# A change to a kernel

A Trainium2 kernel in raw Bass. Each change is traced through the code before it is run; then its result is given, and at the end why.

## The inputs

From the reference program:

~~~python
D_MODEL = 1024
BATCH = 1
SEQ = 256
DEPTH = 2
PLE_DIM = 256
NSA_HEADS = 8
NSA_HEAD_DIM = 64
NSA_GROUPS = 2
NSA_Q_PER_GROUP = NSA_HEADS // NSA_GROUPS
CMP_BLOCK = 32
CMP_STRIDE = 16
CMP_HIDDEN = 4 * NSA_HEAD_DIM
SLC_BLOCK = 64
N_SELECT = 16
WINDOW = 512
Q_BLOCK = 128
RET_HEADS = 4
RET_HEAD_DIM = 128
RET_CHUNK = 128
ROPE_BASE = 10000.0
D_FF = 4 * D_MODEL
EPS = 1e-6
MASK_VALUE = -1e30
FORCE_SCORE = 1e4
NSA_Q_W = NSA_HEADS * NSA_HEAD_DIM
NSA_KV_W = NSA_GROUPS * NSA_HEAD_DIM
NSA_GATE_W = 3 * NSA_HEADS
RET_W = RET_HEADS * RET_HEAD_DIM
IN_SPLITS = (NSA_Q_W, NSA_KV_W, NSA_KV_W, NSA_KV_W, NSA_KV_W, NSA_KV_W, NSA_KV_W, NSA_GATE_W,
             RET_W, RET_W, RET_W, RET_W, D_MODEL, D_MODEL)
D_IN = sum(IN_SPLITS)
N_META = 16
BLOCK = 128
PAD = BLOCK - N_META
ROPE_THETA = 10000.0
NORM_EPS = 1e-6
MASK_VALUE_2 = -1e30
MLA_HEADS = 8
MLA_Q_LORA = 256
MLA_KV_LORA = 128
MLA_NOPE = 64
MLA_ROPE = 32
MLA_V = 64
MLA_QK = MLA_NOPE + MLA_ROPE
SB_HEADS = 8
def setup_inputs(seed=0):
    out = dict(first_inputs(seed))
    for name, value in second_inputs(seed + 1).items():
        if name != "x":
            out[name + "_2"] = value
    return out
def setup_inputs(seed=0):
    import zlib
    import numpy as np
    out = dict(_drawn_inputs(seed))
    spreads = {}
    factors = {'nsa_q_norm': 4.635,
     'nsa_k_norm': 4.069,
     'cmp_pos_k': 8.0,
     'cmp_pos_v': 3.13,
     'norm_ple': 3.335,
     'ln1_g_2': 6.541,
     'mla_cq_norm_g_2': 8.0,
     'mla_ckv_norm_g_2': 8.0,
     'mla_q_norm_g_2': 8.0,
     'mla_k_norm_g_2': 8.0,
     'diff_q_norm_g_2': 8.0,
     'diff_k_norm_g_2': 8.0,
     'diff_lambda_2': 8.0,
     'diff_out_norm_g_2': 8.0,
     'gate_b_2': 8.0,
     'ln2_g_2': 3.762}
    for name, (base, spread) in spreads.items():
        noise = np.random.default_rng([zlib.crc32(name.encode()), seed]).standard_normal(out[name].shape)
        drawn = base * np.exp(spread * noise) if base else spread * noise
        out[name] = __import__('jax').numpy.asarray(drawn.astype(out[name].dtype))
    for name, factor in factors.items():
        out[name] = (out[name] * factor).astype(out[name].dtype)
    return out
~~~

## The kernel

This version passes the check below. Parts that the changes do not touch are left out, as marked.

~~~python
from contextlib import ExitStack
import numpy as np
import concourse.bass as bass
from concourse import mybir
ALU = mybir.AluOpType
ACT = mybir.ActivationFunctionType
F32 = mybir.dt.float32
F32R = mybir.dt.float32r
BF16 = mybir.dt.bfloat16
AX = mybir.AxisListType.X
D, DEPTH, SEQ, META = 1024, 2, 256, 16
KC = D // 128
TOK2 = SEQ + META
# ... lines 14 to 17 left out
ALL = slice(0, 128)
# ... lines 19 to 25 left out
SB_, TB_, YB_ = 3, 5, 7
def unit_columns(u):
    layer = max(n for n in range(LAYERS) if u >= FIRST_UNIT[n])
# ... lines 29 to 73 left out
        first = np.where(diff >= 0, np.exp(lg * np.maximum(diff, 0)), 0.0) * 128 ** -0.5
# ... lines 75 to 96 left out
    first, n1 = offsets(sizes(FIRST))
# ... lines 98 to 113 left out
    def __call__(self, event, by=1):
        assert event not in self.at, event
# ... lines 116 to 121 left out
    def wait_ge(self, signal, event):
        while event not in signal.at:
            yield
        self.wait_count(signal.sem, signal.at[event])
# ... lines 126 to 134 left out
class Signals:
    def __init__(self, semaphore):
        self.all = []
        def new(name):
            self.all.append(Signal(semaphore(name)))
            return self.all[-1]
# ... lines 141 to 146 left out
        self.product, self.norm_summed = new("product"), new("norm_summed")
        self.summed, self.turned, self.scored, self.applied = map(new, ("summed", "turned", "scored", "applied"))
        self.rotated, self.gate_turned, self.hidden_turned = map(new, ("rotated", "gate_turned", "hidden_turned"))
        self.pooled, self.suffixed = new("pooled"), new("suffixed")
        self.hi_made, self.evac_s, self.squared, self.h_hi, self.rs_made = map(
            new, ("hi_made", "evac_s", "squared", "h_hi", "rs_made"))
        self.rms_made, self.exped, self.copied_s, self.act_hi, self.sigmoid = map(
            new, ("rms_made", "exped", "copied_s", "act_hi", "sigmoid"))
        self.f_hi, self.cmp_s, self.logged = new("f_hi"), new("cmp_s"), new("logged")
        self.lo_made, self.evac_v, self.sums_v, self.h_lo, self.x_done = map(
            new, ("lo_made", "evac_v", "sums_v", "h_lo", "x_done"))
# ... lines 158 to 166 stand in the diff
    def __init__(self, nc, enter):
        self.nc, self.at = nc, self.BASE
        tables = const_tables()
# ... lines 170 to 174 left out
        self.lo = place("units_lo", NSPL, UNIT, dt=F32R)
# ... lines 176 to 178 left out
        self.sq = place("sq", 2, 512)
        self.tmp = place("tmp", 2, TOK2)
        self.sums = place("sums", TOK2)
# ... lines 182 to 187 left out
        stage = self.at
        self.merge = place("merge", 16, SEQ)
        begin = self.at
        self.w1 = [place(f"w1_{n}", 2, UNIT) for n in ("k", "v")]
        after = self.at
# ... lines 193 to 214 left out
        self.merged, self.gate2 = place("mq_or_merged", KC, TOK2), place("gate2", KC, TOK2)
# ... lines 216 to 220 left out
        after = self.at
        self.at = latents
        self.c_hi, self.c_lo = (place(f"c_{n}", 3, TOK2, dt=F32R) for n in ("hi", "lo"))
        assert self.at <= after
        self.at = after
        self.o, self.rn2, self.rot2 = place("o", 4, TOK2), place("rn2", 2, TOK2), place("rot2", 2, TOK2)
# ... lines 227 to 237 left out
        self.mq, self.c32 = self.merged, self.gate2[:, 0:3, :]
# ... lines 239 to 258 left out
    def param(self, layer, name, parts=ALL):
        a, n = (self.par1_at if layer < DEPTH else self.par2_at)[name]
        return self.params[layer][parts, a:a + n]
    def act(self, name, layer):
        pair = {"h": self.h, "h2": self.h2, "yn": (self.yn_hi, self.yn_lo), "yr": self.h,
                "mix": self.mix1 if layer < DEPTH else self.mix2, "f": self.f1 if layer < DEPTH else self.f,
                "p": self.p, "c": (self.c_hi, self.c_lo), "o": (self.o_hi, self.o_lo)}[name]
        return pair
    def gain(self, stage):
        what, layer = stage
# ... lines 269 to 275 left out
def layer_tokens(layer):
    return SEQ if layer < DEPTH else TOK2
def query_tokens(layer):
    return TOK2 if DEPTH <= layer < LAYERS - 1 else SEQ
def first_query(layer):
# ... lines 281 to 288 stand in the diff
        self.key, self.unit, self.act, self.evac, self.c, self.kcs, self.k0 = key, unit, act, evac, c, kcs, k0
        self.form, self.width, self.tail, self.start, self.stop = form, width, tail, start, stop
        self.stage, self.arg, self.by = stage, arg, by
        self.nt = layer_tokens(act[1]) if keys else query_tokens(act[1])
        self.bank = self.before = None
class Plan:
# ... lines 295 to 303 left out
    def take(self, slot):
        self.put(*slot)
        if slot[0] == "gate_end":
            _, layer, k = slot
            self.chunk(("in", layer + 1), k)
    def chunk(self, stage, k):
        self.put("chunk", stage, k)
        self.later.append(("chunk_lo", stage, k))
# ... lines 312 to 319 left out
        p.before = self.in_bank.get(p.bank)
# ... lines 321 to 323 left out
        before, self.later = self.later, []
# ... lines 325 to 334 left out
    def product(self, p, halves=(), deferred=(), ends=False):
# ... lines 336 to 349 left out
    def project(self, key, unit, act, evac, args, kcs=KC, columns=UNIT, width=128, fresh=False, early=False, deferred=None, **how):
# ... lines 351 to 362 left out
        for n, arg in enumerate(args):
# ... lines 364 to 390 left out
        stage = ("in", layer)
# ... lines 392 to 463 left out
        for _ in range(2 if len(self.w1_to_come) == 2 else 1):
# ... lines 465 to 486 left out
        for which in range(2):
# ... lines 488 to 502 left out
        stage = ("in", layer)
# ... lines 504 to 506 left out
        def normed(key, unit, name, first, factor=1.0, **how):
# ... lines 508 to 545 left out
        for branch in range(3):
# ... lines 547 to 583 left out
        for part in ("cq", "ckv"):
# ... lines 585 to 648 left out
        for _ in range(AHEAD):
# ... lines 650 to 654 left out
        for layer in range(DEPTH):
            self.first_layer(layer)
        for layer in range(DEPTH, LAYERS):
# ... lines 658 to 671 left out
def rope_first(layer, which, n):
    return first_query(layer) if which == "mq" or n < 2 else 0
def rope_operands(m, layer, which, n):
    first = rope_first(layer, which, n)
    if which == "mq":
        rows = slice(0, 96)
        return m.mq[:96, 2 * n:2 * n + 2, first:], rows, "ones", m.param(layer, "g_q", rows), m.rot_q
    v, gain, turned = ((m.dq, "g_dq", m.rot_dq), (m.dk, "g_dk", m.rot_dk))[n // 2]
    return v[:, 2 * (n % 2):2 * (n % 2) + 2, first:], ALL, "blk64", m.param(layer, gain), turned
# ... lines 681 to 684 left out
def wide(z, rows, first=0):
    return z[:, first:].unsqueeze(1).to_broadcast([rows.stop - rows.start, 2, TOK2 - first])
def tensor_program(nc, m, s, plan):
# ... lines 688 to 694 left out
    def wait_weights(u, low):
# ... lines 696 to 699 left out
    def wait_act(act, k, low):
        name, layer, of = act
        if name in ("h", "h2"):
            yield from pe.wait_ge(s.h_lo if low else s.h_hi, (of, k))
            if of == ("in", DEPTH):
                yield from pe.wait_ge(s.act_lo_p if low else s.act_hi, "meta")
# ... lines 706 to 712 stand in the diff
                yield from pe.wait_ge(s.act_lo_v if low else s.act_hi, ("o", layer, of, "meta"))
        elif name == "yn":
            for t in range(2):
# ... lines 716 to 722 stand in the diff
        for at, (part, k) in enumerate(passes):
            stationary, moving, chunk = sides(k, int(part == 1), int(part == 2))
            yield from wait_weights(u, part == 1)
            yield from wait_act(p.act, chunk, part == 2)
            i = matmul(out, stationary, moving, start=start and at == 0, stop=stop and at == len(passes) - 1,
                       skip_group_check=True)
        i.then_inc(*s.product(event))
    def weights(u, kcs, low):
        return (m.hi, m.lo)[low][:, u % NSPL, :unit_columns(u)].rearrange("p (k c) -> p k c", k=kcs)
    def product(p):
        layer, nt = p.act[1], p.nt
        pair = m.act(p.act[0], layer)
        width = pair[0].shape[2]
        u, cols = p.unit, slice(p.c * p.width, (p.c + 1) * p.width)
# ... lines 737 to 750 left out
    def ff2(p, kb, u):
        f, nt = m.act(*p.act[:2]), p.nt
        cols = slice(p.c * 128, (p.c + 1) * 128)
# ... lines 754 to 772 left out
        nt = tokens(stage)
# ... lines 774 to 779 left out
        for n, (a, _) in enumerate((TILES1 if stage[1] < DEPTH else TILES2) if stage[0] == "in" else ()):
# ... lines 781 to 784 left out
        event = ("nsa", layer, name)
# ... lines 786 to 827 left out
        for event in after_nsa(layer):
# ... lines 829 to 900 left out
        for which in range(2):
# ... lines 902 to 928 left out
    def latent_norm(layer, part):
        n = 2 if part == "cq" else 1
        yield from wait_free(TB_)
        yield from pe.wait_ge(s.squared, ("latent", layer, part))
        nt = query_tokens(layer) if part == "cq" else TOK2
        for k in range(n):
            i = matmul(ps[:, TB_, :nt], m.const("ones"), m.sq[:, k, :nt], start=k == 0, stop=k == n - 1)
        i.then_inc(*s.summed(("latent", layer, part)))
        free[TB_] = [(s.rms_made, ("latent", layer, part))]
# ... lines 938 to 945 left out
    def rope_norm(layer, which, n):
        v, rows, ones, _, turned = rope_operands(m, layer, which, n)
        event, nt = ("rope", layer, which, n), TOK2 - rope_first(layer, which, n)
        yield from wait_free(SB_, SB_ + 1)
        yield from pe.wait_ge(s.squared, event)
        for half in range(2):
            i = matmul(ps[rows, SB_ + half, :nt], m.const(ones, rows)[:, :rows.stop], m.sq[rows, half, :nt],
                       start=True, stop=True)
        i.then_inc(*s.summed(event))
        yield from wait_free(TB_, TB_ + 1)
        yield from pe.wait_ge(s.gains_p, layer)
        for half in range(2):
            i = matmul(ps[rows, TB_ + half, :nt], turned[rows, :rows.stop], v[:, half, :], start=True, stop=True)
        i.then_inc(*s.rotated(event))
        free[SB_] = free[SB_ + 1] = [(s.rms_made, event)]
        free[TB_] = free[TB_ + 1] = [(s.small_v, ("rope_sin", layer, which, n))]
    def key_norm(layer, n):
        rows = slice(0, 96)
# ... lines 964 to 976 left out
        query, key, _ = softmax_operands(name)
        event = (name, layer, k)
# ... lines 979 to 1003 left out
        e, _, _, width = softmax_memory(m, name)
        event, rows = (name, layer, k), TILES2[t][1]
# ... lines 1006 to 1023 left out
        _, pt, ptm, width = softmax_memory(m, name)
        _, _, value = softmax_operands(name)
        event, (q0, cols) = (name, layer, k), TILES2[t]
# ... lines 1027 to 1054 left out
        q0 = first_query(layer)
# ... lines 1056 to 1067 left out
        sp, spm, q0 = m.sp, m.spm, first_query(layer)
# ... lines 1069 to 1094 left out
        q0 = first_query(layer)
# ... lines 1096 to 1113 left out
        nt = query_tokens(layer)
        matmul(ps[:, TB_, :nt], m.const("ones"), m.sq[:, h % 2, :nt], start=True, stop=True).then_inc(*s.summed(("o", layer, h)))
        free[TB_] = [(s.rms_made, ("o", layer, h))]
    do = {"product": product, "ff2": ff2, "compress": compress, "norm_sum": norm_sum, "nsa_norm": nsa_norm, "nsa_gate": nsa_gate,
# ... lines 1118 to 1121 left out
    for kind, *of in plan.slots:
        name, _, step = kind.partition("_")
        if kind in do:
            yield from do[kind](*of)
        elif name in ("mla", "diff"):
# ... lines 1127 to 1129 left out
def chunk_views(m, stage, k):
    nt, pair = chunk_tokens(stage), m.normed(stage)
    width = pair[0].shape[2]
    return m.x[:, k, TOK2 - nt:], [z[:, k, width - nt:] for z in pair]
# ... lines 1134 to 1138 left out
LATENTS = {"cq": (0, 2), "ckv": (2, 1)}
def scalar_program(nc, m, s, plan):
    act, ps = Engine(nc.scalar, s.step["scalar"]), m.ps
    activation = nc.scalar.activation
    def inverse_rms(dst, sums, dim, factor=1):
        bias = m.const("eps" if factor == 1 else f"eps{factor}", slice(0, sums.shape[0]))
        activation(dst, sums, ACT.Ln, bias=bias, scale=factor / dim).then_inc(*act.stepped())
        act.own()
        return activation(dst, dst, ACT.Exp, scale=-0.5)
    def begin():
# ... lines 1149 to 1151 left out
        for layer in range(LAYERS):
            src = m.ins["params1" if layer < DEPTH else "params2"][layer % DEPTH]
            event = "params" if layer == LAYERS - 1 else ("params", layer)
            nc.scalar.dma_start(m.params[layer][:, :], src).then_inc(*s.params_in(event, 16))
# ... lines 1156 to 1158 left out
    def hi(u, half):
        n, slot = unit_columns(u) // 2, u % NSPL
        cols = slice(half * n, half * n + n)
        if u >= NSPL:
            yield from act.wait_ge(s.product, plan.unit_end[u - NSPL])
# ... lines 1164 to 1166 left out
    def chunk(stage, k):
        x, (high, _) = chunk_views(m, stage, k)
        nt = chunk_tokens(stage)
        if stage == ("in", 0):
            yield from act.wait_ge(s.x_in, "x")
            yield from act.wait_ge(s.gains_in, "gains")
        else:
# ... lines 1174 to 1180 stand in the diff
    def norm_sum(stage):
        nt = tokens(stage)
        width = nt
        if stage[0] == "in":
            width += len(TILES1 if stage[1] < DEPTH else TILES2)
# ... lines 1186 to 1188 left out
    def start_meta():
        yield from act.wait_ge(s.small_v, "meta_scaled")
        activation(m.h[0][:, :, :META], packed(m.tmp), ACT.Copy).then_inc(*s.act_hi("meta"))
        yield from act.wait_ge(s.both_in, "both")
        yield from act.wait_ge(s.sums_v, (("in", 0), KC - 1))
        activation(packed(m.sq), m.x[:, :, :META], ACT.Square).then_inc(*s.squared("meta"))
        activation(m.ident_b[:, :], m.const("ident"), ACT.Copy)
        activation(m.causal_b[:, :], m.const("causal_neg"), ACT.Copy).then_inc(*s.copied_s("masks"))
    def evac(p):
        if p.evac == "rows":
            kv = p.arg
            low, up = m.kv_rows[0:64, 2 * kv, :], m.kv_rows[64:128, 2 * kv + 1, :]
            yield from act.wait_ge(s.evac_v, p.key)
            activation(low[:, 257:275], low[:, 256:257].to_broadcast([64, 18]), ACT.Copy)
            activation(up[:, 256:274], up[:, 255:256].to_broadcast([64, 18]), ACT.Copy).then_inc(*s.copied_s(("tail", *p.key)))
            yield from act.wait_ge(s.copied_s, ("tail", *p.key))
            nc.scalar.dma_start(m.kv_rows[64:128, 2 * kv, 1:274], low[:, 2:275]).then_inc(*s.swapped[kv]((p.act[1], 0), 16))
            nc.scalar.dma_start(m.kv_rows[0:64, 2 * kv + 1, 1:274], up[:, 0:273]).then_inc(*s.swapped[kv]((p.act[1], 1), 16))
        elif p.evac == "tokens":
            name, tile, first, rows = p.arg
            dst = {"vtok": m.vtok, "rv": m.rv, "sbv": m.sbv if p.act[1] >= DEPTH else None, "dv": m.dv}[name]
            yield from act.wait_ge(s.product, p.key)
            yield from act.wait_ge(s.rs_made, p.stage)
            i = activation(dst[:rows, tile, first:first + 256], ps[:rows, p.bank, :256], ACT.Copy,
                           scale=m.rs[:rows, TOK2 + p.c:TOK2 + p.c + 1])
            i.then_inc(*s.evac_s(p.key))
        elif p.evac == "copy" and p.by == "s":
            name, n = p.arg
            yield from act.wait_ge(s.product, p.key)
            if name == "mv":
                rows = TILES2[n][1]
                i = activation(m.mv[:rows, n, :], ps[:rows, p.bank, :], ACT.Copy)
            else:
                rows = 96 if name == "mq" else 64
                i = activation((m.mq if name == "mq" else m.mk)[:rows, n, TOK2 - p.nt:], ps[:rows, p.bank, :p.nt], ACT.Copy)
            i.then_inc(*s.evac_s(p.key))
# ... lines 1225 to 1231 stand in the diff
            g = m.tmp[:, k % 2, :SEQ]
            yield from act.wait_ge(s.evac_v, p.key)
            activation(g, g, ACT.Sigmoid).then_inc(*s.sigmoid(("ple", layer, k)))
    def w1_load(layer, kv, half):
        if layer:
            yield from act.wait_ge(s.product, ("ff2", layer - 1, 3, 1, 3))
        i = nc.scalar.dma_start(m.w1[kv][:, half, :], m.ins["w1"][layer, kv, half])
        i.then_inc(*s.w1_in[2 * kv + half](layer, 16))
    def compress(layer, kv):
        yield from act.wait_ge(s.pooled, ("compress", layer, kv))
        i = activation(m.hidden_sums[:, kv, :], ps[:, SB_ + kv, :256], ACT.Copy)
        i.then_inc(*s.cmp_s(("sums", layer, kv)))
    def nsa_square(layer, name):
        for c in range(2):
            yield from act.wait_ge(s.evac_v, (name, layer, c))
        yield from act.wait_ge(s.small_v, "meta_sums")
        activation(m.sq[:, 0, :], nsa_heads(m, name), ACT.Square).then_inc(*s.squared(("nsa", layer, name)))
    def nsa_norm(layer, name):
        event = ("nsa", layer, name)
# ... lines 1251 to 1258 left out
    def nsa_hidden(layer, kv):
# ... lines 1260 to 1276 left out
    def nsa_scores(layer, n, kind, t, br, pair):
        event, e = ("nsa", layer, n), m.e1[:, n % 2, :]
# ... lines 1279 to 1285 left out
        negated, sums = (m.small1[:, n % 2, a, :] for a in range(2))
# ... lines 1287 to 1329 left out
    def mix(layer, k):
        src, event = (m.merge, (layer, k)) if layer < DEPTH else (m.merged, (layer, 2, k))
        cols = slice(0 if layer < DEPTH else first_query(layer), None)
        yield from act.wait_ge(s.mixed, event)
        activation(m.act("mix", layer)[0][:, k, cols], src[:, k, cols], ACT.Copy).then_inc(*s.act_hi(("mix", layer, k)))
# ... lines 1335 to 1348 left out
        q0, nq = first_query(layer), query_tokens(layer)
# ... lines 1350 to 1358 left out
    def latent_norm(layer, part):
        event, (first, n) = ("latent", layer, part), LATENTS[part]
        yield from act.wait_ge(s.summed, event)
        if part == "ckv":
            yield from act.wait_ge(s.normed, ("latent", layer, 1))
        q0 = first_query(layer) if part == "cq" else 0
        inverse_rms(m.rn2[:, 0, q0:], ps[:, TB_, :TOK2 - q0], 128 * n).then_inc(*s.rms_made(event))
        for k in range(first, first + n):
            yield from act.wait_ge(s.normed, ("latent", layer, k))
            activation(m.c_hi[:, k, q0:], m.c32[:, k, q0:], ACT.Copy).then_inc(*s.act_hi(("c", layer, k)))
# ... lines 1369 to 1378 left out
        nt = TOK2 - rope_first(layer, which, n)
        activation(m.sq[rows, :, :nt], v, ACT.Square).then_inc(*s.squared(("rope", layer, which, n)))
    def rope_norm(layer, which, n):
        _, rows, *_ = rope_operands(m, layer, which, n)
        event = ("rope", layer, which, n)
        dim, factor = (96, 96) if which == "mq" else (64, 64 if n < 2 else 1)
        yield from act.wait_ge(s.summed, event)
        before = (which, layer, n - 1) if n else ("latent", layer, 2) if which == "mq" else ("mq", layer, 3)
        yield from act.wait_ge(s.normed, before)
        first = rope_first(layer, which, n)
        sums = ps[rows, SB_:SB_ + 2, :TOK2 - first]
        inverse_rms(m.rn2[rows, :, first:], sums, dim, factor).then_inc(*s.rms_made(event))
# ... lines 1391 to 1396 left out
        low = slice(0, 64)
# ... lines 1398 to 1409 left out
        event = (name, layer, k)
# ... lines 1411 to 1415 left out
        rows, seen = TILES2[t][1], sum(TILES2[t])
        negated, sums = (m.small2[:rows, k % 2, c, :2] for c in range(2))
# ... lines 1418 to 1425 left out
        _, _, ptm, width = softmax_memory(m, name)
        event, cols = (name, layer, k), (64 if t == 2 else 128) * width
# ... lines 1428 to 1435 left out
        event = (name, layer, k)
# ... lines 1437 to 1456 left out
        q0 = first_query(layer)
# ... lines 1458 to 1467 left out
        q0 = first_query(layer)
        for part, t, z in (("a", m.ex[:, :, :], ps[:, SB_:SB_ + 2, :384]),
                           ("b", m.exm[:, :, q0:], ps[:META, TB_:TB_ + 2, q0:TOK2])):
# ... lines 1471 to 1480 left out
        q0 = first_query(layer)
# ... lines 1482 to 1485 left out
        q0 = first_query(layer)
# ... lines 1487 to 1494 left out
    do = {"hi": hi, "chunk": chunk, "norm_sum": norm_sum, "start_meta": start_meta, "evac": evac, "w1_load": w1_load,
# ... lines 1496 to 1503 left out
    for kind, *of in plan.slots:
        name, _, step = kind.partition("_")
        if kind in do:
            yield from do[kind](*of)
        elif name in ("mla", "diff"):
            yield from {"scores": softmax_scores, "turn": softmax_turn, "apply": softmax_apply}[step](name, *of)
def vector_program(nc, m, s, plan):
    vec, ps = Engine(nc.vector, s.step["vector"]), m.ps
    tt, stt, ts = nc.vector.tensor_tensor, nc.vector.scalar_tensor_tensor, nc.vector.tensor_scalar
    def lo(u, half):
        slot = u % NSPL
        n = unit_columns(u) // 2
        cols = slice(half * n, half * n + n)
# ... lines 1517 to 1533 stand in the diff
        i = stt(low, x, m.gain(stage)[:, k:k + 1], high.bitcast(F32), ALU.mult, ALU.subtract)
        i.then_inc(*s.h_lo((stage, k)))
    def start_meta():
# ... lines 1537 to 1539 left out
        tt(packed(m.tmp), m.x[:, :, :META], gains, ALU.mult).then_inc(*s.small_v("meta_scaled"))
        yield from vec.wait_ge(s.squared, "meta")
        i = nc.vector.reduce_sum(m.sums[:, :META], packed(m.sq).rearrange("p k t -> p t k"), AX)
        i.then_inc(*s.small_v("meta_sums"))
    def normed_place(p):
        name, n, _ = p.arg
# ... lines 1546 to 1552 left out
    def evac(p):
        layer, nt = p.act[1], p.nt
        rs = m.rs[:, TOK2 - nt:TOK2]
        out = ps[:, p.bank, :nt] if p.bank is not None else None
        if p.evac == "normed":
            dst, rows = normed_place(p)
# ... lines 1559 to 1576 left out
        elif p.evac == "relu_squared":
            yield from vec.wait_ge(s.product, p.key)
            yield from vec.wait_ge(s.rs_made, p.stage)
            if p.arg >= 2:
                yield from vec.wait_ge(s.f_lo, (layer, p.arg - 2))
            stt(m.tmp[:, p.arg % 2, :nt], out, 0.0, rs, ALU.max, ALU.mult).then_inc(*s.evac_v(p.key))
        elif p.evac == "residual":
            x = m.x[:, p.arg, TOK2 - nt:]
            yield from vec.wait_ge(s.product, finished(p))
            tt(x, x, out, ALU.add).then_inc(*s.x_done((p.stage, p.arg)))
        elif p.evac == "ple":
            yield from vec.wait_ge(s.product, p.key)
            nc.vector.tensor_copy(m.ple[:, p.arg, :], out).then_inc(*s.evac_v(p.key))
        elif p.evac == "gated":
            yield from vec.wait_ge(s.product, p.key)
# ... lines 1592 to 1594 left out
            tt(m.tmp[:, p.arg % 2, :nt], out, rs, ALU.mult).then_inc(*s.evac_v(p.key))
        elif p.evac in ("merge_nsa", "merge_ret"):
            k = p.arg if p.evac == "merge_nsa" else 8 + p.arg
# ... lines 1598 to 1603 stand in the diff
            yield from vec.wait_ge(s.rs_made, p.stage)
            if branch == 2:
                yield from vec.wait_ge(s.mixed, (layer, 1, k))
            tt(m.gate2[:, k, TOK2 - nt:], out, rs, ALU.mult).then_inc(*s.evac_v(p.key))
        elif p.evac == "branch":
            branch, k = p.arg
# ... lines 1610 to 1621 stand in the diff
        g, x = m.tmp[:, k % 2, :SEQ], m.x[:, k, META:]
        yield from vec.wait_ge(s.sigmoid, ("ple", layer, k))
        yield from vec.wait_ge(s.evac_v, ("ple", layer, k))
        tt(g, g, m.ple[:, k, :], ALU.mult).then_inc(*vec.stepped())
        vec.own()
        tt(x, x, g, ALU.add).then_inc(*s.x_done((("in", layer + 1), k)))
    def z_sum(layer, kv):
# ... lines 1629 to 1631 left out
        for g in range(2):
            places = m.z32[:, kv, :].rearrange("p (c g n) -> p c g n", c=16, g=2)[:, 0:8, g, :]
            src = m.kv_rows[:, 2 * kv + g, 1:257].rearrange("p (n c two) -> p c n two", c=8, two=2)[:, :, :, 0]
            i = tt(places, src, pos, ALU.add)
        i.then_inc(*s.small_v(("z", layer, kv)))
    def nsa_hidden(layer, kv):
# ... lines 1638 to 1656 left out
    def nsa_scores(layer, n, kind, t, br, pair):
        event, e = ("nsa", layer, n), m.e1[:, n % 2, :]
        negated, sums, f = (m.small1[:, n % 2, a, :] for a in range(3))
# ... lines 1660 to 1714 left out
    def rope(layer, which, pair):
# ... lines 1716 to 1724 left out
        tt(v, v, m.rot1[:, :, :], ALU.add).then_inc(*s.normed(("rope", layer, which, pair)))
# ... lines 1726 to 1734 left out
        tt(v, v, m.rn1[:, :256], ALU.mult).then_inc(*s.normed(("ret", layer, h)))
    def ret_gate(layer):
        yield from vec.wait_ge(s.small_p, ("rg", layer))
# ... lines 1738 to 1750 stand in the diff
        yield from vec.wait_ge(s.exped, ("lambda", layer))
        tt(m.neg_lam[:, :], m.lam_sums[:, 1:2], m.lam_sums[:, 0:1], ALU.subtract).then_inc(*vec.stepped())
        vec.own()
        tt(m.neg_lam[:, :], m.neg_lam[:, :], m.param(layer, "lam_init"), ALU.subtract)
        i = tt(m.g_out[:, :], m.param(layer, "g_do"), m.param(layer, "one_less"), ALU.mult)
        i.then_inc(*s.small_v(("neg_lam", layer)))
    def latent_norm(layer, part):
        first, n = LATENTS[part]
        yield from vec.wait_ge(s.rms_made, ("latent", layer, part))
        q0 = first_query(layer) if part == "cq" else 0
# ... lines 1761 to 1778 stand in the diff
        up = slice(64, 96)
        yield from vec.wait_ge(s.squared, ("key_rope", layer))
        i = ts(m.kr[up, :], m.kr[up, :], m.param(layer, "g_k", up), None, ALU.mult)
        i.then_inc(*s.small_v(("kr_gain", layer)))
    def key_rope(layer):
        up = slice(64, 96)
# ... lines 1785 to 1789 left out
        tt(m.kr[up, :], m.kr[up, :], m.rot_k[up, :], ALU.add).then_inc(*s.small_v(("kr", layer)))
    def key_norm(layer, n):
        low, up, pair = slice(0, 64), slice(64, 96), slice(2 * n, 2 * n + 2)
# ... lines 1793 to 1796 left out
    def softmax_scores(name, layer, k, g, t):
        e, _, _, width = softmax_memory(m, name)
        event = (name, layer, k)
# ... lines 1800 to 1802 left out
        if t == 2:
            scores = ps[:META, SB_:SB_ + 2, :64].rearrange("p s (g k) -> p s g k", g=4)
            ev = e[:META, k % 2, :, :64].rearrange("p s (g k) -> p s g k", g=4)
            negated, sums, f = (m.small2[:META, k % 2, c, :].rearrange("p (s g) -> p s g", s=2) for c in range(3))
# ... lines 1807 to 1824 left out
        rows, seen = TILES2[t][1], sum(TILES2[t])
        ev = e[:rows, k % 2, :, :seen]
        negated, sums, f = (m.small2[:rows, k % 2, c, :2] for c in range(3))
# ... lines 1828 to 1839 left out
    def softmax_turn(name, layer, k, g, t):
        if t == 2:
            return
        _, pt, _, width = softmax_memory(m, name)
        event = (name, layer, k)
        dst, src = (z.rearrange("p (s k c) -> p s k c", s=2, k=2)[:, :width, :t + 1, :] for z in (pt, ps[:, TB_, :]))
# ... lines 1846 to 1849 left out
    def softmax_apply(name, layer, k, g, t):
        if name == "mla" and t != 1:
            part = "meta" if t == 2 else g
            if t == 2:
                src, places = ps[:, YB_, :64].rearrange("p (g t) -> p g t", g=4), (ALL, slice(None), slice(0, META))
            else:
                src, places = ps[:, YB_, META:TOK2], (ALL, g, slice(META, TOK2))
# ... lines 1857 to 1860 left out
        q0 = first_query(layer)
# ... lines 1862 to 1866 left out
    def stick_scores(layer, p):
        sp, spm = m.sp[:, :, :384], m.spm
        yield from vec.wait_ge(s.logged, ("a", layer, p))
        stt(sp, ps[:, SB_:SB_ + 2, :384], 0.0, m.ex[:, :, :], ALU.max, ALU.add).then_inc(*vec.stepped())
# ... lines 1871 to 1879 left out
        stt(spm, ps[:META, TB_:TB_ + 2, :TOK2], 0.0, m.exm, ALU.max, ALU.add).then_inc(*vec.stepped())
        first = spm[:, :, :META]
        strict = m.const("strict_01", slice(0, META))[:, :META].unsqueeze(1).to_broadcast([META, 2, META])
        vec.own()
        tt(first, first, strict, ALU.mult).then_inc(*s.small_v(("keep_b", layer, p)))
    def stick_apply(layer, p):
        yield from vec.wait_ge(s.act_hi, ("o", layer, 1, p))
# ... lines 1887 to 1893 stand in the diff
          "key_rope_start": key_rope_start, "key_rope": key_rope, "key_norm": key_norm, "diff_norm": diff_norm,
          "stick_scores": stick_scores, "stick_apply": stick_apply}
    for kind, *of in plan.slots:
        name, _, step = kind.partition("_")
        if kind in do:
            yield from do[kind](*of)
        elif name in ("mla", "diff"):
            yield from {"scores": softmax_scores, "turn": softmax_turn, "apply": softmax_apply}[step](name, *of)
# ... lines 1902 to 1937 stand in the diff
        pos = m.param(layer, "pos_v" if kv else "pos_k")[:, 8:16].unsqueeze(2).to_broadcast([128, 8, 16])
        for g in range(2):
            places = m.z32[:, kv, :].rearrange("p (c g n) -> p c g n", c=16, g=2)[:, 8:16, g, :]
            src = m.kv_rows[:, 2 * kv + g, 17:273].rearrange("p (n c two) -> p c n two", c=8, two=2)[:, :, :, 0]
            i = tt(places, src, pos, ALU.add)
        i.then_inc(*s.small_p(("z", layer, kv)))
    def nsa_hidden(layer, kv):
        zc, z2, ez = (m.scratch[:, kv, a, :] for a in range(3))
        yield from pool.wait_ge(s.cmp_s, ("copied", layer, kv))
        ts(z2, z2, 0.044715, 1.0, ALU.mult, ALU.add).then_inc(*pool.stepped())
        pool.own()
        tt(z2, z2, zc, ALU.mult).then_inc(*s.cmp_p(("poly", layer, kv)))
        yield from pool.wait_ge(s.cmp_v, (layer, kv))
        hidden = m.hid[:, kv, :, :].rearrange("p a b -> p (a b)")
        tt(hidden, zc, ez, ALU.mult).then_inc(*s.cmp_p(("hidden", layer, kv)))
    def nsa_scores(layer, n, kind, t, br, pair):
        if kind == "keys":
# ... lines 1955 to 1958 left out
            tt(last, last, wide_f, ALU.mult).then_inc(*s.scaled_p(("nsa", layer, n)))
    def nsa_apply(layer, n, kind, t, br, pair):
        if kind == "keys" and br == 1 and pair == t:
            cols = slice(128 * t, 128 * t + 128)
            yield from pool.wait_ge(s.act_hi, ("yn", layer, t))
            i = tt(m.yn_lo[:, :, cols], m.yn[:, :, cols], m.yn_hi[:, :, cols].bitcast(F32), ALU.subtract)
            i.then_inc(*s.act_lo_p(("yn", layer, t)))
    def ret_gate(layer):
        yield from pool.wait_ge(s.sigmoid, (layer, "rg"))
        tt(m.sig_rg, m.sig_rg, m.rg[:, :, :], ALU.mult).then_inc(*s.small_p(("rg", layer)))
# ... lines 1969 to 2006 stand in the diff
def sync_program(nc, m, s, plan):
    sp = Engine(nc.sync)
# ... lines 2009 to 2038 left out
def _first_units(a, i):
    w = a["w_in"][i]
    at = np.cumsum([0, 512, 128, 128, 128, 128, 128, 128, 24, 512, 512, 512, 512, 1024, 1024])
    q, kc, vc, ks, vs, kw, vw, gate, rq, rk, rv, rg, ma, mb = (w[:, at[n]:at[n + 1]] for n in range(14))
# ... lines 2043 to 2061 left out
    rows = lambda z: z.reshape(16, 2, 64).transpose(1, 2, 0).reshape(128, 16)
# ... lines 2063 to 2067 left out
def _second_units(a, i):
    w = a["w_in_2"][i]
    at = np.cumsum([0, 256, 128, 32, 512, 512, 512, 512, 512, 512, 3 * D])
    cq, ckv, kr, sq, sk, sv, dq, dk, dv, gates = (w[:, at[n]:at[n + 1]] for n in range(10))
# ... lines 2072 to 2130 left out
~~~

## The check

Each version is built for the chip and then run in the instruction-level simulator with its race detector on. The run must end, and the outputs must be finite and agree with the reference within bounds. A version can fail by a data race, a semaphore race, a deadlock, NaN or inf, wrong values, a read of memory that it has not written, or a refusal by the build. The simulator fills memory that was never written with NaN and refuses most reads of bytes that still belong to an earlier tile.

## Change 1, to the kernel above

~~~diff
--- before.py
+++ after.py
@@ -158,9 +158,9 @@
         self.normed, self.maxed, self.factored, self.scaled_v, self.copied_v, self.act_lo_v = map(
             new, ("normed", "maxed", "factored", "scaled_v", "copied_v", "act_lo_v"))
         self.f_lo, self.turned_v, self.cmp_v, self.small_v = map(new, ("f_lo", "turned_v", "cmp_v", "small_v"))
-        self.sums_p, self.squared_p, self.scaled_p, self.act_lo_p = map(new, ("sums_p", "squared_p", "scaled_p", "act_lo_p"))
-        self.mixed, self.cmp_p, self.gains_p, self.roped_p, self.small_p = map(
-            new, ("mixed", "cmp_p", "gains_p", "roped_p", "small_p"))
+        self.mixed, self.roped = new("mixed"), new("roped")
+        self.scaled_p, self.act_lo_p, self.cmp_p, self.gains_p, self.small_p = map(
+            new, ("scaled_p", "act_lo_p", "cmp_p", "gains_p", "small_p"))
         self.step = {e: semaphore(f"{e}_step") for e in ("tensor", "scalar", "vector", "gpsimd", "sync")}
 class Memory:
     BASE, END = 16512, 229344
@@ -281,8 +281,6 @@
     return TOK2 - query_tokens(layer)
 def chunk_tokens(stage):
     return tokens(stage) if stage != ("in", DEPTH) else SEQ
-def sums_on(stage, k):
-    return "v" if k == KC - 1 or (stage == ("in", 0) and k % 2) else "p"
 class Product:
     def __init__(self, key, unit, act, evac, c=0, kcs=KC, k0=0, form="weights", width=128, tail=0, start=True, stop=True,
                  stage=None, arg=None, by="v", keys=False):
@@ -706,7 +704,7 @@
         elif name == "f":
             yield from pe.wait_ge(s.f_lo if low else s.f_hi, (layer, k))
         elif name == "mix":
-            yield from pe.wait_ge((s.act_lo_v if k % 2 else s.act_lo_p) if low else s.act_hi, ("mix", layer, k))
+            yield from pe.wait_ge(s.act_lo_v if low else s.act_hi, ("mix", layer, k))
         elif name == "o":
             yield from pe.wait_ge(s.act_lo_v if low else s.act_hi, ("o", layer, of, k))
             if of == 0 and first_query(layer) == 0:
@@ -716,7 +714,7 @@
                 yield from pe.wait_ge(s.act_lo_p if low else s.act_hi, ("yn", layer, t))
         else:
             event = (name, layer, k) if name == "c" else (name, layer)
-            yield from pe.wait_ge(s.act_lo_p if low else s.act_hi, event)
+            yield from pe.wait_ge((s.act_lo_v if name == "c" else s.act_lo_p) if low else s.act_hi, event)
     def three_passes(p, u, out, sides, start, stop, event):
         n = p.kcs
         passes = [(part, k) for ks in (range(n - p.tail), range(n - p.tail, n)) for part in range(3) for k in ks]
@@ -1174,7 +1172,7 @@
             yield from act.wait_ge(s.params_in, "params")
             yield from act.wait_ge(s.x_done, (stage, k))
         if k >= 3:
-            yield from act.wait_ge(s.sums_v if sums_on(stage, k - 2) == "v" else s.sums_p, (stage, k - 2))
+            yield from act.wait_ge(s.sums_v, (stage, k - 2))
         squares = m.sq[:, k % 2, :nt] if k else m.sums[:, TOK2 - nt:]
         activation(squares, x, ACT.Square).then_inc(*s.squared((stage, k)))
         activation(high, x, ACT.Copy, scale=m.gain(stage)[:, k:k + 1]).then_inc(*s.h_hi((stage, k)))
@@ -1225,7 +1223,8 @@
         elif p.evac == "relu_squared":
             layer, k = p.act[1], p.arg
             yield from act.wait_ge(s.evac_v, p.key)
-            i = activation(m.act("f", layer)[0][:, k, :p.nt], m.tmp[:, k % 2, :p.nt], ACT.Square)
+            activation(m.act("f", layer)[0][:, k, :p.nt], m.tmp[:, k % 2, :p.nt], ACT.Square)
+            i = activation(m.tmp[:, k % 2, :p.nt], m.tmp[:, k % 2, :p.nt], ACT.Square)
             i.then_inc(*s.f_hi((layer, k)))
         elif p.evac == "gated":
             layer, k = p.act[1], p.arg
@@ -1517,17 +1516,15 @@
         yield from vec.wait_ge(s.hi_made, (u, half))
         i = tt(m.lo[:, slot, cols], m.raw[:, u % NRAW, cols], m.hi[:, slot, cols].bitcast(F32), ALU.subtract)
         i.then_inc(*s.lo_made((u, half)))
-    def chunk(stage, k):
-        if not k or sums_on(stage, k) != "v":
-            return
+    def chunk_lo(stage, k):
+        x, (high, low) = chunk_views(m, stage, k)
         nt = chunk_tokens(stage)
         cols = m.sums[:, TOK2 - nt:]
-        yield from vec.wait_ge(s.squared, (stage, k))
-        if k > 1:
-            yield from vec.wait_ge(s.sums_v if sums_on(stage, k - 1) == "v" else s.sums_p, (stage, k - 1))
-        tt(cols, cols, m.sq[:, k % 2, :nt], ALU.add).then_inc(*s.sums_v((stage, k)))
-    def chunk_lo(stage, k):
-        x, (high, low) = chunk_views(m, stage, k)
+        if k:
+            yield from vec.wait_ge(s.squared, (stage, k))
+            if k > 1:
+                yield from vec.wait_ge(s.sums_v, (stage, k - 1))
+            tt(cols, cols, m.sq[:, k % 2, :nt], ALU.add).then_inc(*s.sums_v((stage, k)))
         yield from vec.wait_ge(s.h_hi, (stage, k))
         if stage != ("in", 0):
             yield from vec.wait_ge(s.params_in, "params")
@@ -1598,6 +1595,9 @@
             yield from vec.wait_ge(s.product, p.key)
             yield from vec.wait_ge(s.sigmoid, (layer, k))
             tt(m.merge[:, k, :], m.merge[:, k, :], out, ALU.mult).then_inc(*s.evac_v(p.key))
+            if p.evac == "merge_ret":
+                yield from vec.wait_ge(s.evac_v, p.key)
+                tt(m.merge[:, p.arg, :], m.merge[:, p.arg, :], m.merge[:, k, :], ALU.add).then_inc(*s.mixed((layer, p.arg)))
         elif p.evac == "gate":
             branch, k = p.key[2], p.arg
             yield from vec.wait_ge(s.product, p.key)
@@ -1610,12 +1610,15 @@
             yield from vec.wait_ge(s.product, p.key)
             yield from vec.wait_ge(s.sigmoid, (layer, branch, k))
             gate = m.gate2[:, k, TOK2 - nt:]
-            dst = gate if branch else m.merged[:, k, TOK2 - nt:]
-            tt(dst, gate, out, ALU.mult).then_inc(*s.evac_v(p.key))
+            merged = m.merged[:, k, TOK2 - nt:]
+            tt(gate if branch else merged, gate, out, ALU.mult).then_inc(*s.evac_v(p.key))
+            if branch:
+                yield from vec.wait_ge(s.evac_v, p.key)
+                tt(merged, merged, gate, ALU.add).then_inc(*s.mixed((layer, branch, k)))
     def f_lo(p):
         layer, k, nt = p.act[1], p.arg, p.nt
         high, low = m.act("f", layer)
-        yield from vec.wait_ge(s.squared_p, (layer, k))
+        yield from vec.wait_ge(s.f_hi, (layer, k))
         i = tt(low[:, k, :nt], m.tmp[:, k % 2, :nt], high[:, k, :nt].bitcast(F32), ALU.subtract)
         i.then_inc(*s.f_lo((layer, k)))
     def gate_end(layer, k):
@@ -1738,13 +1741,12 @@
         yield from vec.wait_ge(s.normed, ("ret", layer, 3))
         tt(m.yr[:, :, :], m.yr[:, :, :], m.sig_rg, ALU.mult).then_inc(*s.small_v(("yr", layer)))
     def mix(layer, k):
-        if k % 2:
-            src = m.merge if layer < DEPTH else m.merged
-            high, low = m.act("mix", layer)
-            cols = slice(0 if layer < DEPTH else first_query(layer), None)
-            yield from vec.wait_ge(s.act_hi, ("mix", layer, k))
-            i = tt(low[:, k, cols], src[:, k, cols], high[:, k, cols].bitcast(F32), ALU.subtract)
-            i.then_inc(*s.act_lo_v(("mix", layer, k)))
+        src = m.merge if layer < DEPTH else m.merged
+        high, low = m.act("mix", layer)
+        cols = slice(0 if layer < DEPTH else first_query(layer), None)
+        yield from vec.wait_ge(s.act_hi, ("mix", layer, k))
+        i = tt(low[:, k, cols], src[:, k, cols], high[:, k, cols].bitcast(F32), ALU.subtract)
+        i.then_inc(*s.act_lo_v(("mix", layer, k)))
     def lambda_(layer):
         lam = m.param(layer, "lam").rearrange("p (a b) -> p a b", b=2)
         tt(m.lam_sums[:, :], lam[:, :, 0], lam[:, :, 1], ALU.mult).then_inc(*s.small_v(("lambda", layer)))
@@ -1761,18 +1763,24 @@
         for k in range(first, first + n):
             v, gain = m.c32[:, k, q0:], m.param(layer, f"g_{part}")[:, k - first:k - first + 1]
             stt(v, v, gain, m.rn2[:, 0, q0:], ALU.mult, ALU.mult).then_inc(*s.normed(("latent", layer, k)))
+        for k in range(first, first + n):
+            yield from vec.wait_ge(s.act_hi, ("c", layer, k))
+            i = tt(m.c_lo[:, k, q0:], m.c32[:, k, q0:], m.c_hi[:, k, q0:].bitcast(F32), ALU.subtract)
+            i.then_inc(*s.act_lo_v(("c", layer, k)))
     def rope_norm(layer, which, n):
         v, rows, _, gain, _ = rope_operands(m, layer, which, n)
         cos, sin = (m.const(f"{c}_{'mla' if which == 'mq' else 'diff'}", rows) for c in ("cos", "sin"))
         event, first = ("rope", layer, which, n), rope_first(layer, which, n)
         rot = m.rot2[rows, :, first:]
         if n:
-            yield from vec.wait_ge(s.roped_p, (which, layer, n - 1))
+            yield from vec.wait_ge(s.roped, (which, layer, n - 1))
         yield from vec.wait_ge(s.rotated, event)
         i = tt(rot, ps[rows, TB_:TB_ + 2, :TOK2 - first], wide(sin, rows, first), ALU.mult)
         i.then_inc(*s.small_v(("rope_sin", layer, which, n)))
         stt(v, v, gain, wide(cos, rows, first), ALU.mult, ALU.mult).then_inc(*s.small_v(("rope_cos", layer, which, n)))
-        yield from vec.wait_ge(s.roped_p, (which, layer, n))
+        yield from vec.wait_ge(s.small_v, ("rope_cos", layer, which, n))
+        tt(v, v, rot, ALU.add).then_inc(*s.roped((which, layer, n)))
+        yield from vec.wait_ge(s.roped, (which, layer, n))
         yield from vec.wait_ge(s.rms_made, event)
         tt(v, v, m.rn2[rows, :, first:], ALU.mult).then_inc(*s.normed((which, layer, n)))
     def key_rope_start(layer):
@@ -1887,7 +1895,7 @@
         q0 = first_query(layer)
         i = tt(m.o_lo[:, p, q0:], ps[:, YB_, q0:TOK2], m.o_hi[:, p, q0:].bitcast(F32), ALU.subtract)
         i.then_inc(*s.act_lo_v(("o", layer, 1, p)))
-    do = {"lo": lo, "chunk": chunk, "chunk_lo": chunk_lo, "start_meta": start_meta, "evac": evac, "f_lo": f_lo,
+    do = {"lo": lo, "chunk_lo": chunk_lo, "start_meta": start_meta, "evac": evac, "f_lo": f_lo,
           "gate_end": gate_end, "z_sum": z_sum, "nsa_hidden": nsa_hidden, "nsa_norm": nsa_norm, "nsa_gate": nsa_gate, "nsa_kc": nsa_kc,
           "nsa_scores": nsa_scores, "nsa_turn": nsa_turn, "rope": rope, "ret_scores": ret_scores, "ret_apply": ret_apply,
           "ret_gate": ret_gate, "mix": mix, "lambda": lambda_, "latent_norm": latent_norm, "rope_norm": rope_norm,
@@ -1902,36 +1910,10 @@
 def gpsimd_program(nc, m, s, plan):
     pool = Engine(nc.gpsimd, s.step["gpsimd"])
     tt, ts = nc.gpsimd.tensor_tensor, nc.gpsimd.tensor_scalar
-    def chunk(stage, k):
-        if not k or sums_on(stage, k) != "p":
-            return
-        nt = chunk_tokens(stage)
-        cols = m.sums[:, TOK2 - nt:]
-        yield from pool.wait_ge(s.squared, (stage, k))
-        if k > 1:
-            yield from pool.wait_ge(s.sums_v if sums_on(stage, k - 1) == "v" else s.sums_p, (stage, k - 1))
-        tt(cols, cols, m.sq[:, k % 2, :nt], ALU.add).then_inc(*s.sums_p((stage, k)))
     def start_meta():
         yield from pool.wait_ge(s.act_hi, "meta")
         i = tt(m.h[1][:, :, :META], packed(m.tmp), m.h[0][:, :, :META].bitcast(F32), ALU.subtract)
         i.then_inc(*s.act_lo_p("meta"))
-    def evac(p):
-        layer = p.act[1]
-        if p.evac == "relu_squared":
-            r = m.tmp[:, p.arg % 2, :p.nt]
-            yield from pool.wait_ge(s.f_hi, (layer, p.arg))
-            tt(r, r, r, ALU.mult).then_inc(*s.squared_p((layer, p.arg)))
-        elif p.evac == "merge_ret":
-            k = p.arg
-            yield from pool.wait_ge(s.evac_v, p.key)
-            tt(m.merge[:, k, :], m.merge[:, k, :], m.merge[:, 8 + k, :], ALU.add).then_inc(*s.mixed((layer, k)))
-        elif p.evac == "branch" and p.arg[0]:
-            branch, k = p.arg
-            yield from pool.wait_ge(s.evac_v, p.key)
-            if branch == 2:
-                yield from pool.wait_ge(s.mixed, (layer, 1, k))
-            merged = m.merged[:, k, TOK2 - p.nt:]
-            tt(merged, merged, m.gate2[:, k, TOK2 - p.nt:], ALU.add).then_inc(*s.mixed((layer, branch, k)))
     def z_sum(layer, kv):
         yield from pool.wait_ge(s.params_in, "params")
         yield from pool.wait_ge(s.swapped[kv], (layer, 1))
@@ -1969,38 +1951,21 @@
         yield from pool.wait_ge(s.act_hi, ("yr", layer))
         i = tt(m.h[1][:, 4:8, META:], m.yr[:, :, :], m.h[0][:, 4:8, META:].bitcast(F32), ALU.subtract)
         i.then_inc(*s.act_lo_p(("yr", layer)))
-    def mix(layer, k):
-        if k % 2 == 0:
-            src = m.merge if layer < DEPTH else m.merged
-            high, low = m.act("mix", layer)
-            cols = slice(0 if layer < DEPTH else first_query(layer), None)
-            yield from pool.wait_ge(s.act_hi, ("mix", layer, k))
-            i = tt(low[:, k, cols], src[:, k, cols], high[:, k, cols].bitcast(F32), ALU.subtract)
-            i.then_inc(*s.act_lo_p(("mix", layer, k)))
     def p_split(layer):
         yield from pool.wait_ge(s.act_hi, ("p", layer))
         i = tt(m.p[1][:, :, :], m.p_raw[:, :, :], m.p[0][:, :, :].bitcast(F32), ALU.subtract)
         i.then_inc(*s.act_lo_p(("p", layer)))
-    def latent_norm(layer, part):
-        first, n = LATENTS[part]
-        q0 = first_query(layer) if part == "cq" else 0
-        for k in range(first, first + n):
-            yield from pool.wait_ge(s.act_hi, ("c", layer, k))
-            i = tt(m.c_lo[:, k, q0:], m.c32[:, k, q0:], m.c_hi[:, k, q0:].bitcast(F32), ALU.subtract)
-            i.then_inc(*s.act_lo_p(("c", layer, k)))
     def second_gains(layer):
         yield from pool.wait_ge(s.second_in, "consts")
+        if layer > DEPTH:
+            yield from pool.wait_ge(s.gains_p, layer - 1)
         for dst, rot, gain, rows in ((m.rot_q, "rot_mla", "g_q", slice(0, 96)), (m.rot_dq, "rot_diff", "g_dq", ALL),
                                      (m.rot_dk, "rot_diff", "g_dk", ALL)):
             i = ts(dst[rows, :], m.const(rot, rows), m.param(layer, gain, rows), None, ALU.mult)
         i.then_inc(*s.gains_p(layer))
-    def rope_norm(layer, which, n):
-        v, rows, *_ = rope_operands(m, layer, which, n)
-        yield from pool.wait_ge(s.small_v, ("rope_cos", layer, which, n))
-        tt(v, v, m.rot2[rows, :, rope_first(layer, which, n):], ALU.add).then_inc(*s.roped_p((which, layer, n)))
-    do = {"chunk": chunk, "start_meta": start_meta, "evac": evac, "z_sum": z_sum, "nsa_hidden": nsa_hidden,
-          "nsa_scores": nsa_scores, "nsa_apply": nsa_apply, "ret_gate": ret_gate, "mix": mix, "p_split": p_split,
-          "latent_norm": latent_norm, "second_gains": second_gains, "rope_norm": rope_norm}
+    do = {"start_meta": start_meta, "z_sum": z_sum, "nsa_hidden": nsa_hidden,
+          "nsa_scores": nsa_scores, "nsa_apply": nsa_apply, "ret_gate": ret_gate, "p_split": p_split,
+          "second_gains": second_gains}
     for kind, *of in plan.slots:
         if kind in do:
             yield from do[kind](*of)
~~~

### Trace

**Step 1. The hunks.**
- Signals: `sums_p`, `squared_p` and `roped_p` go; `roped` is new; `mixed` is kept.
- `sums_on` is removed.
- PE `wait_act`: "mix" and "c" low halves now wait on `act_lo_v`.
- ACT `chunk`: waits only on `sums_v` for k-2.
- ACT `relu_squared`: a second Square, in place on `m.tmp`, carries `f_hi`.
- DVE `chunk` folds into `chunk_lo`; all sums adds run there.
- DVE `evac` gains the `merge_ret` add and the `branch` add, both raising `mixed`.
- DVE `f_lo` waits on `f_hi`.
- DVE `mix` handles every k.
- DVE `latent_norm` writes `c_lo`.
- DVE `rope_norm` does the `v + rot` add and raises `roped`.
- Pool loses `chunk`, `evac`, `mix`, `latent_norm` and `rope_norm`; `second_gains` gains a wait on `gains_p` of layer-1.

**Step 2. Chunk sums.** For k=0 ACT squares straight into `m.sums`. For k=1 DVE waits on `squared` (stage,1) and adds `m.sq[:,1]`. For k=2 it waits on `sums_v` (stage,1) as well. ACT at k=3 waits on `sums_v` (stage,1) before rewriting `m.sq[:,1]`; at k=7 it waits on (stage,5). Is k=1 ordered after the k=0 write of `m.sums`? `squared` (stage,1) is a later increment by the same ACT signal than (stage,0), so it is. The adds now sit in the deferred slot. Where the plan flushes `later` against `start_meta` is left out, so a cycle there cannot be formed from printed lines.

**Step 3. relu_squared.** DVE writes `m.tmp[:,k%2]` and raises `evac_v`. ACT reads it into high, then squares it in place, with `f_hi` on the second instruction. Can the in-place write overtake the first read? The Trainium skill calls the ACT queue strict FIFO, and neither of these two depends on the other's output, but no wait stands between the read and the overwrite, so this is left open. `f_lo` then waits on `f_hi` and subtracts high from tmp, both holding r². The tmp slot is reused only after `f_lo` (layer, arg-2). PE still has `f_hi` for high, raised by the later of the two. Values match the old r*r within rounding.

**Step 4. merge_ret.** The product into `merge[8+arg]` raises `evac_v`; DVE waits on that same event and adds into `merge[arg]`. The merge_nsa result has an earlier `evac_v` count when it was issued first, and the same wait then covers it. `mixed` (layer,arg) is raised by DVE alone, so increments come from one engine.

**Step 5. branch.** Branch 0 writes `merged`, branch 1 writes the gate, waits on its `evac_v`, adds and raises `mixed` (layer,1,k). For branch 2 the old explicit wait on `mixed` (layer,1,k) went with the Pool code. Is the branch-1 sum visible to the branch-2 add? The branch-2 `gate` evacuation on DVE keeps `if branch == 2: yield from vec.wait_ge(s.mixed, (layer, 1, k))`, and it comes before on the same engine. The read-after-write is covered.

**Step 6. mix and c.** ACT waits on `mixed`, copies, raises `act_hi`; DVE waits on `act_hi` and writes low, raising `act_lo_v`, which PE now awaits for all k. For "c", ACT waits on `normed` (latent,k), which DVE raises before its own new wait on `act_hi` (c,k). For ckv ACT also waits on `normed` (latent,1), raised during cq. No cycle shows. "yr" and "p" remain on `act_lo_p`, and Pool still raises those. Aliasing of the mix and c buffers is in left-out lines.

**Step 7. rope_norm on DVE.** `rope_sin`, then `rope_cos`, then a wait on `rope_cos`, which covers the earlier sin count. The add raises `roped`, which is awaited before the final multiply along with `rms_made`. For n=1 the wait on `roped` (which, layer, 0) guards `rot2`. ACT's next `rms_made` needs `normed` of n-1, already issued. The operands are SBUF float32 with the same start partition, so they are legal on DVE.

**Step 8. Waits lost from Pool.** The removed `rope_norm` held `pool.wait_ge(s.small_v, ("rope_cos", layer, which, n))`. That event follows DVE's wait on `s.rotated`, which PE raises on the matmul reading `turned`. So it told Pool that PE had finished reading `m.rot_q`, `m.rot_dq` or `m.rot_dk` for that layer. Who now gives Pool that order?

The destinations in `second_gains` carry no layer index: `dst[rows, :]` on the same three tiles. With DEPTH = 2, the second layers start at 2. `layer % DEPTH` indexing of `params2` and the new `if layer > DEPTH` indicate a layer 3. Pool's calls:
- layer 2: wait `second_in`, write the three tiles, raise `gains_p` (2);
- layer 3: wait `second_in` (already met), wait `gains_p` (2), write the same tiles, raise `gains_p` (3).

`gains_p` (2) is Pool's own increment. It orders write after write and says nothing about PE. PE in `rope_norm` waits on `gains_p` (2), then multiplies by `turned[rows, :rows.stop]`; its completion goes to `rotated`, which only DVE awaits.

**Step 9. Could another Pool slot close it?** The printed `do` for Pool is complete: `start_meta`, `z_sum`, `nsa_hidden`, `nsa_scores`, `nsa_apply`, `ret_gate`, `p_split`, `second_gains`. The NSA, retention and PLE work is named for the first layers. The old per-layer Pool waits in layer 2 were `branch`, `relu_squared`, `mix`, `latent_norm`, `rope_norm` and `chunk`, and all are gone. Slot position in the plan creates no wait by itself: Pool skips slots it has no function for. Nothing stops the layer-3 write from following the layer-2 write immediately, long before PE turns the layer-2 queries and keys.

**Step 10. Weighing.** Steps 2 to 7 close on printed lines apart from the unseen flush order and aliasing, and step 3's overwrite without a wait. Step 8 leaves PE's layer-2 reads of `rot_q`, `rot_dq` and `rot_dk` unordered with Pool's layer-3 writes. Wrong layer-2 rotations could follow, but the race detector should meet the unordered pair first. The forecast is a data race on those tiles.

Verdict before the run: it fails with a data race (chance of passing: 6 in 100).

### Result

The version failed with a data race.

~~~text
RaceCondition: Single-core race (core 0)
WRITE(h2_hi_129) without proper synchronization with prior op WRITE(rot_q_115) which is Pool instruction #52, but this WRITE is only synchronized with Pool instructions through #47.
Prior Instruction I-8937 :  PL TensorScalarPtr wait:S[gains_p]>=1 out=[dt.float32@rot_q_115_set:[[128, 96], [1, 128]]] in=[dt.float32@consts_52_set+1155:[[2787, 96], [1, 128]], dt.float32@params_3_67_set+19:[[54, 96], [1, 1]]] op0=AluOpType.mult reverse0=False op1=AluOpType.bypass reverse1=False apply_transpose=False is_tensor_scalar_addr=False is_scalar_tensor_tensor=False is_tensor_tensor_scan=False negate_second_output=False 
Current Instruction I-11292 : ACT Activation out=[dt.float32r@h2_hi_129_set+1536:[[2048, 128], [1, 256]]] in=[dt.float32@x_res_53_set+1648:[[2176, 128], [1, 256]], 0, dt.float32@params_1_65_set+14:[[314, 128], [1, 1]], 0] func=ActivationFunctionType.Copy  update:S[h_hi]++1
~~~

## Trying a fix

The prior write is Pool's `rot_q` from `params_3`, waiting only `gains_p>=1`: `second_gains(3)`. The current write is ACT's `chunk`, filling `h2_hi` block 6 (1536 / 256) with a `params_1` gain, so layer 1 still runs. ACT knows Pool through #47, not #52. The two tiles evidently share bytes. Removing Pool's `chunk`, `evac` and `mix` removed the waits that held Pool back; `gains_p` is its own count. Step 8 saw layer 3 overtake PE's layer-2 reads, but not both calls overtaking layer 1. Each call must wait for the preceding layer. `x_done` of `("in", layer)`, last chunk, supplies both: ACT's `chunk` already awaits it, and DVE raises it after consuming the preceding layer's products and, in layer 2, `rotated`.

~~~diff
--- before.py
+++ after.py
@@ -1958,4 +1958,5 @@
     def second_gains(layer):
         yield from pool.wait_ge(s.second_in, "consts")
+        yield from pool.wait_ge(s.x_done, (("in", layer), KC - 1))
         if layer > DEPTH:
             yield from pool.wait_ge(s.gains_p, layer - 1)
~~~

For layer 2 the wait follows layer 1's last gated product, so `h2` should be finished; for layer 3 it follows layer 2's `rotated` waits on DVE. The main risk is a deadlock if the unseen plan puts `second_gains(2)` before `p_split(1)`, which is unlikely. Another lost Pool order or a buffer alias in left-out lines could also show in the second layers. A pass is more likely than not. Chance of passing: 77 in 100.

The patched version passed the check.

The run confirms that one line in `second_gains` ends the reported race without deadlock (not run on a chip). It cures the fault but adds more order than needed: layer 3's tables now wait for the end of layer 2, although, as far as the printed lines show, layer 2's last `rotated` would do. That `x_done` of `("in", layer)` follows the whole preceding layer rests partly on left-out lines. No run tested the layer-3 wait alone.

## Why change 1 failed

An engine's own count orders its own writes; of another engine's accesses it carries only what the engine had waited for before the increment. `second_gains` waited for none of the ACT or PE accesses concerned, so Pool's `gains_p` could not hold `second_gains` behind ACT or PE. The rule follows from engines having separate instruction streams that meet only through semaphores.

Before the change, Pool's in-order `chunk`, `evac` and `mix` blocks (`pool.wait_ge(s.squared, (stage, k))`, `s.f_hi`, `s.act_hi`) held it back until the earlier layers were far enough. Where the plan puts `second_gains`, and the addresses of `rot_q` and `h2`, are in left-out lines; the overlap is read from the message.

The results on a chip would likely be wrong (not run): h2 data could overwrite the rotation tables before PE reads them, and the Trainium skill's architecture overview calls unsynchronised access to the same memory a real hazard.

The trace in hindsight. Right outcome by a partly wrong cause. Step 8 decided it: `gains_p` is "Pool's own increment", and step 9 that the layer-3 write may follow "immediately". Step 10 then expects the unordered pair to be "PE's layer-2 reads"; the reported pair is Pool against ACT, in overlapped memory. Step 6 left only the aliasing of the mix and c buffers to unseen lines; the trace never asked whether the rotation tables share bytes with h2, nor what holds Pool's table writes behind the first layers.

Step 3's "reused only after `f_lo` (layer, arg-2)" holds only for `p.arg >= 2`; the code puts no such wait on 0 and 1. The unseen flush order (step 2) was not what failed here. The PE pair is likely real too, and likely closed in the patched version: DVE waits on `rotated` in layer 2 before it raises the `x_done` that the layer-3 call awaits.

To carry over. When an engine loses work, list every wait that work gave its remaining reads and writes, and ask what still orders those against all other users of the same bytes, tiles under other names included.
